# A change to a kernel

A Trainium2 kernel in Tile for eight cores. Each change is traced through the code before it is run; then its result is given, and at the end why.

## The inputs

From the reference program:

~~~python
D_MODEL = 1024
BATCH = 1
SEQ = 512
DEPTH = 1
HEAD_DIM = 64
N_MIX_HEADS = D_MODEL // HEAD_DIM
HEADS_PER_MIXER = N_MIX_HEADS // 4
GROUP_WIDTH = HEADS_PER_MIXER * HEAD_DIM
Q_BLOCK = 128
MOBA_BLOCK = 256
MOBA_TOPK = 3
MLA_Q_RANK = D_MODEL // 4
MLA_KV_RANK = D_MODEL // 8
MLA_NOPE = HEAD_DIM
MLA_ROPE = HEAD_DIM // 2
MLA_V = HEAD_DIM
ROPE_THETA = 10000.0
DILATED_BRANCHES = ((128, 1), (512, 4), (2048, 16))
SWA_WINDOW = 128
SWA_KV_HEADS = 2
SWA_KV_WIDTH = SWA_KV_HEADS * HEAD_DIM
D_FF = 4 * D_MODEL
EPS = 1e-6
NEG = -1e30
COL_WIDTHS = (GROUP_WIDTH, GROUP_WIDTH, GROUP_WIDTH,
              MLA_Q_RANK, MLA_KV_RANK, MLA_ROPE,
              GROUP_WIDTH, GROUP_WIDTH, GROUP_WIDTH,
              GROUP_WIDTH, SWA_KV_WIDTH, SWA_KV_WIDTH)
IN_COLS = sum(COL_WIDTHS)
kernel_name = "hybrid_parallel_moba_mla_dilated_swa"
_drawn_inputs = setup_float32
def setup_float32(seed: int = 0) -> dict:
    key = jax.random.key(0)
    ks = jax.random.split(key, 24)
    f = jnp.float32
    H = HEADS_PER_MIXER
    w = lambda k, shape, fan_in: jax.random.normal(k, shape, f) * (fan_in ** -0.5)
    g = lambda k, shape: 1.0 + 0.02 * jax.random.normal(k, shape, f)
    return {
        "x": jax.random.normal(ks[0], (BATCH, SEQ, D_MODEL), f),
        "attn_norm_g": g(ks[1], (DEPTH, D_MODEL)),
        "w_in": w(ks[2], (DEPTH, D_MODEL, IN_COLS), D_MODEL),
        "moba_q_g": g(ks[3], (DEPTH, HEAD_DIM)),
        "moba_k_g": g(ks[4], (DEPTH, HEAD_DIM)),
        "mla_qlat_g": g(ks[5], (DEPTH, MLA_Q_RANK)),
        "mla_kvlat_g": g(ks[6], (DEPTH, MLA_KV_RANK)),
        "mla_w_uq": w(ks[7], (DEPTH, MLA_Q_RANK, H * (MLA_NOPE + MLA_ROPE)), MLA_Q_RANK),
        "mla_w_ukv": w(ks[8], (DEPTH, MLA_KV_RANK, H * (MLA_NOPE + MLA_V)), MLA_KV_RANK),
        "mla_q_g": g(ks[9], (DEPTH, MLA_NOPE + MLA_ROPE)),
        "mla_k_g": g(ks[10], (DEPTH, MLA_NOPE + MLA_ROPE)),
        "dil_q_g": g(ks[11], (DEPTH, HEAD_DIM)),
        "dil_k_g": g(ks[12], (DEPTH, HEAD_DIM)),
        "swa_q_g": g(ks[13], (DEPTH, HEAD_DIM)),
        "swa_k_g": g(ks[14], (DEPTH, HEAD_DIM)),
        "swa_sinks": 0.5 * jax.random.normal(ks[15], (DEPTH, H), f),
        "group_out_g": g(ks[16], (DEPTH, 4, GROUP_WIDTH)),
        "w_o": w(ks[17], (DEPTH, D_MODEL, D_MODEL), D_MODEL),
        "mlp_norm_g": g(ks[18], (DEPTH, D_MODEL)),
        "w_up": w(ks[19], (DEPTH, D_MODEL, D_FF), D_MODEL),
        "w_down": w(ks[20], (DEPTH, D_FF, D_MODEL), D_FF),
    }
def setup_float32(seed=0):
    import zlib
    import numpy as np
    out = dict(_drawn_inputs(seed))
    spreads = {}
    factors = {'moba_q_g': 8.0,
     'moba_k_g': 8.0,
     'mla_qlat_g': 7.415,
     'mla_kvlat_g': 4.609,
     'mla_q_g': 6.94,
     'mla_k_g': 7.186,
     'dil_q_g': 8.0,
     'dil_k_g': 8.0,
     'swa_q_g': 8.0,
     'swa_k_g': 8.0,
     'swa_sinks': 8.0,
     'group_out_g': 3.773,
     'mlp_norm_g': 3.826}
    for name, (base, spread) in spreads.items():
        noise = np.random.default_rng([zlib.crc32(name.encode()), seed]).standard_normal(out[name].shape)
        drawn = base * np.exp(spread * noise) if base else spread * noise
        out[name] = __import__('jax').numpy.asarray(drawn.astype(out[name].dtype))
    for name, factor in factors.items():
        out[name] = (out[name] * factor).astype(out[name].dtype)
    return out
def setup_inputs():
    return {k: jnp.asarray(v).astype(jnp.bfloat16) for k, v in setup_float32(0).items()}
~~~

## The kernel

This version passes the check below. Lines that stand in the diff are not repeated here, as marked.

~~~python
import numpy as np
import ml_dtypes
from contextlib import ExitStack
from concourse import mybir, bass
BF = mybir.dt.bfloat16
F16 = mybir.dt.float16
F32 = mybir.dt.float32
I32 = mybir.dt.int32
ACT = mybir.ActivationFunctionType
ALU = mybir.AluOpType
AXL = mybir.AxisListType
G8 = [list(range(8))]
EPS = 1e-6
NEG = -1e30
bf16 = ml_dtypes.bfloat16
def input_shard_spec():
    ab = ("core_a", "core_b")
    al = ("core_a", "core_b", "hbm")
    return {
        "mla_w_uq": (None, None, ab),
        "mla_w_ukv": (None, None, ab),
        "swa_sinks": (None, ab),
        "w_up": (None, None, al),
        "w_down": (None, al, None),
    }
def _consts():
    idx = np.arange(1, 13, dtype=np.float32).reshape(4, 3)
    slopes = np.exp2(-8.0 * idx / 12).astype(np.float32)
    i = np.arange(128)
    pos = np.arange(512).astype(np.float32)
    q, k = i[:, None], i[None, :]
    tri = np.where(k <= q, 0.0, NEG)
    prev = np.where(k > q, 0.0, NEG)
    dil = np.zeros((128, 512))
    for d in range(4):
        rel = q - k + d * 128
        c = ((rel <= 128) * 1 + (rel % 4 == 0) * 1 + (rel % 16 == 0) * 1) * (rel >= 0)
        dil[:, (3 - d) * 128:(4 - d) * 128] = np.where(c > 0, np.log(np.maximum(c, 1)), NEG)
    inv = 1.0 / (10000.0 ** (np.arange(0, 32, 2, dtype=np.float32) / 32))
    ang = pos[None, :] * inv[:, None]
# ... lines 41 to 47 stand in the diff
            for j in range(3):
# ... lines 49 to 55 stand in the diff
    for t in range(4):
        sel[p, t, t * 16 + p % 16] = 1
    dup = np.zeros((128, 128))
    for r in range(64):
        dup[64 + r, r % 32] = dup[64 + r, 32 + r % 32] = 1
    am = np.concatenate([prev, tri, dup[:, 0:64]], 1)
# ... lines 62 to 72 stand in the diff
    with ExitStack() as st_:
        st_.enter_context(tc.manual_schedule())
        sb = st_.enter_context(tc.sbuf_pool(name="sb", bufs=1))
        wk = st_.enter_context(tc.sbuf_pool(name="wk", bufs=2))
        ps = st_.enter_context(tc.psum_pool(name="ps", bufs=1))
        dma = nc.sync.dma_start
        pdma = nc.gpsimd.dma_start
        identt = sb.tile([128, 128], BF, name="ident")
        nc.scalar.dma_start(out=identt[:], in_=id_d[:, :])
        ident = identt[:]
        xb = sb.tile([128, 4, 1024], BF, name="xb")
        nc.scalar.dma_start(out=xb[:, 0, :], in_=x[0:128, :])
        grA = sb.tile([8, 128], BF, name="grA")
        nc.scalar.dma_start(out=grA[:], in_=ins["attn_norm_g"][0].rearrange("(k p) -> k p", p=128))
# ... lines 87 to 93 stand in the diff
        for m, nm in enumerate(("moba", "dil", "swa")):
            pdma(out=grR[m:m + 1, 0:64], in_=ins[nm + "_q_g"][:, :])
            pdma(out=grR[m:m + 1, 64:128], in_=ins[nm + "_k_g"][:, :])
        pdma(out=grM[0:1, 0:96], in_=ins["mla_q_g"][:, :])
        pdma(out=grM[1:2, 0:96], in_=ins["mla_k_g"][:, :])
        pdma(out=grL[0:8, :], in_=ins["mlp_norm_g"][0].rearrange("(k p) -> k p", p=128))
        gog = ins["group_out_g"][0].rearrange("(m2 bb) (h d) -> m2 bb h d", m2=2, h=4)
        for m2 in range(2):
            for bb in range(2):
                pdma(out=grL[8 + bb * 4:12 + bb * 4, m2 * 64:(m2 + 1) * 64], in_=gog[m2, bb])
        ones = sb.tile([128, 128], BF, name="ones")
        nc.vector.memset(ones[:], 1.0)
        ones = ones[:]
        warm = sb.tile([128, 512], BF, name="warm")
        nc.vector.memset(warm[:], 1.0)
        pid = nc.partition_id()
        h = pid // 2
        b = pid % 2
        xo = sb.tile([64, 1024], BF, name="xo")
        dma(out=xo[:], in_=x.rearrange("(t r a) c -> r t a c", t=4, r=8)[bass.ds(pid, 1)][0])
        wl = sb.tile([128, 8, 448], BF, name="wl")
        for kk in range(2):
            dma(out=wl[:, kk * 4:kk * 4 + 4, 0:416], in_=w_in[:, kk * 4:kk * 4 + 4, 768:1184])
        for i in range(1, 4):
            dma(out=xb[:, i, :], in_=x[i * 128:(i + 1) * 128, :])
        nc.scalar.preload_act_table_set("natural_log_exp_and_others")
        epsc = sb.tile([128, 1], F32, name="epsc")
        nc.vector.memset(epsc[:], EPS)
        bd64 = sb.tile([128, 128], BF, name="bd64")
        nc.vector.memset(bd64[:], 0.0)
        nc.vector.memset(bd64[0:64, 0:64], 1 / 64)
        nc.vector.memset(bd64[64:128, 64:128], 1 / 64)
# ... lines 126 to 135 stand in the diff
            pg_ = ps.tile([128, 16], BF, name="pgf", tag="st", bufs=1)
            o = 0
            for r, k in rows:
                nc.tensor.transpose(pg_[:, o:o + k], r, ident[0:k, 0:k])
                o += k
            nc.vector.tensor_copy(dst, pg_[:, 0:n])
        def dummies(n):
            pw = ps.tile([128, 512], F32, name="pw", tag="st", bufs=1)
            for _ in range(n):
# ... lines 145 to 164 stand in the diff
        soq = soi[:].bitcast(F32)[:, :, 64:66]
        wo = sb.tile([128, 2, 4, 1024], BF, name="wo")
        wu = sb.tile([128, 8, 512], BF, name="wu")
        wd = sb.tile([128, 4, 1024], BF, name="wd")
        gls = sb.tile([128, 384], BF, name="gls")
        def late_loads():
            dma(out=gls[:], in_=gl_d[:, :])
            wod = ins["w_o"][0].rearrange("(m2 bb h d) c -> m2 bb d h c", m2=2, bb=2, h=4)
            for bb in range(2):
                for m2 in range(2):
                    dma(out=wo[m2 * 64:(m2 + 1) * 64, bb], in_=wod[m2, bb])
            dma(out=wu[:], in_=ins["w_up"][0].rearrange("(k p) c -> p k c", p=128))
            dma(out=wd[:], in_=ins["w_down"][0].rearrange("(k p) c -> p k c", p=128))
        def rsq(dst, src, bias=None):
            ln = wk.tile([128, 512], F32, name="ln")
            if bias is None:
                nc.scalar.activation(ln[:], src, ACT.Ln)
# ... lines 182 to 188 stand in the diff
            yield
# ... lines 190 to 229 stand in the diff
            for j in range(nb):
                nc.tensor.transpose(pt[:, j, :], P[:, j * 128:(j + 1) * 128], ident)
# ... lines 232 to 239 stand in the diff
            for j in range(nb):
# ... lines 241 to 246 stand in the diff
        def pipeline(units):
            live = []
            units = list(units)
            while units or live:
                if units:
                    live.insert(0, units.pop(0))
                for u in list(live):
                    if next(u, "end") == "end":
                        live.remove(u)
        def role_a():
            wq = sb.tile([128, 8, 128], BF, name="wqA")
            dma(out=wq[:, :, 0:64], in_=w_in[:, :, bass.ds(h * 64 + 1952, 64)])
            dma(out=wq[:, :, 64:128], in_=w_in[:, :, bass.ds((h // 2) * 64 + 2208, 64)])
            wv = sb.tile([128, 8, 64], BF, name="wvA")
            dma(out=wv[:], in_=w_in[:, :, bass.ds((h // 2) * 64 + 2336, 64)])
            wukv = sb.tile([128, 128], BF, name="wukv")
            dma(out=wukv[:], in_=ins["mla_w_ukv"][0])
            wuq = sb.tile([128, 2, 128], BF, name="wuq")
            dma(out=wuq[:, :, 0:96], in_=ins["mla_w_uq"][0].rearrange("(k p) c -> p k c", p=128))
            am = sb.tile([128, 320], BF, name="am")
            dma(out=am[:], in_=am_d[:, :])
# ... lines 268 to 277 stand in the diff
            nc.gpsimd.tensor_copy(wuq[:, :, 112:128], wuq[:, :, 64:80])
            gr = sb.tile([128, 5], F32, name="gr")
            gains(gr[:], 5, (grM[:], 2), (grR[:], 3))
            gs = sb.tile([128, 2], F32, name="gsA")
            nc.gpsimd.tensor_scalar(gs[0:64, 1:2], gr[0:64, 4:5], 0.125, None, ALU.mult)
            nc.gpsimd.tensor_scalar(gs[:, 0:1], gr[:, 0:1], float(96 ** -0.5), None, ALU.mult)
# ... lines 284 to 343 stand in the diff
            bm = sb.tile([128, 640], BF, name="bm")
# ... lines 345 to 396 stand in the diff
            lno = sb.tile([64, 1], F32, name="lno")
# ... lines 398 to 446 stand in the diff
                role_b()
            identf = sb.tile([128, 128], F32, name="identf")
            nc.gpsimd.tensor_copy(identf[:], ident)
            gsumf = sb.tile([128, 128], F32, name="gsumf")
            nc.gpsimd.tensor_copy(gsumf[:], gls[:, 0:128])
# ... lines 452 to 457 stand in the diff
            nc.vector.tensor_copy(sq1[:].rearrange("p (t m) -> p t m", t=4), r1i[:].bitcast(F32)[:, :, 64:66])
            pg = ps.tile([128, 8], F32, name="pg", tag="st", bufs=1)
            nc.tensor.matmul(pg[:], gsumf[:], sq1[:], start=True, stop=True)
            lg = sb.tile([128, 8], F32, name="lg")
            nc.scalar.activation(lg[:], pg[:], ACT.Ln, bias=epsc[:], scale=1.0 / 256)
            rg = sb.tile([128, 8], F32, name="rg")
            nc.scalar.activation(rg[:], lg[:], ACT.Exp, scale=-0.5)
            dg = sb.tile([128, 8, 128], BF, name="dg")
            pot = ps.tile([128, 4, 128], F32, name="pot", tag="mm", bufs=3)
            for j in range(8):
                t, m2 = j // 2, j % 2
                if j % 4 == 3:
                    nc.scalar.activation(dg[:, j, :], ident, ACT.Copy, scale=rg[:, j:j + 1])
                else:
                    (nc.gpsimd if j % 4 == 2 else nc.vector).tensor_scalar(dg[:, j, :], ident, rg[:, j:j + 1], None, ALU.mult)
                nc.tensor.matmul(pot[m2 * 64:(m2 + 1) * 64, t, :], r1[:, t, m2 * 64:(m2 + 1) * 64], dg[:, j, :], start=True, stop=True)
            oT = sb.tile([128, 2, 4, 64], BF, name="oT")
            for bb in range(2):
                nc.vector.tensor_tensor(
                    oT[:, bb].rearrange("p h (t a) -> p t h a", t=4),
                    pot[:].rearrange("p t (h b a) -> p b t h a", h=4, b=2)[:, 1 - bb],
                    gl[:, 8 + bb * 4:12 + bb * 4].unsqueeze(1).unsqueeze(3).to_broadcast([128, 4, 4, 16]), ALU.mult)
            py = ps.tile([128, 8, 64], F32, name="py", tag="mm", bufs=3)
            xmT = sb.tile([128, 8, 64], F32, name="xmT")
            xs = [sb.tile([128, 4, 64], BF, name="xs%d" % j) for j in range(2)]
            for j in range(2):
                for f in range(j * 4, j * 4 + 4):
                    for bb in range(2):
                        for hh in range(4):
                            nc.tensor.matmul(py[:, f, :], wo[:, bb, hh, f * 128:(f + 1) * 128], oT[:, bb, hh], start=(bb + hh == 0), stop=(bb + hh == 4))
                fs = slice(j * 4, j * 4 + 4)
                nc.vector.tensor_tensor(xmT[:, fs, :], py[:, fs, :], xoT[:, fs, :], ALU.add)
                nc.vector.tensor_tensor(xs[j][:], xmT[:, fs, :], gl[:, j * 4:j * 4 + 4].unsqueeze(2).to_broadcast([128, 4, 64]), ALU.mult)
                inc = cc.remote_dma_broadcast_einops(ev[j][:].rearrange("p r k c -> p r (k c)"), xs[j][:].rearrange("p k c -> p (k c)"), remote_sem=S_[1 + j], repeat="R p f -> S p R f")
                cc.wait_inc(S_[1 + j], inc, acquire=[ev[j][:]])
            uT = sb.tile([128, 4, 512], BF, name="uT")
            tags = (("mm", 3), ("mm", 3), ("o", 2), ("o", 2))
            pus = [ps.tile([128, 512], F32, name="pu%d" % f, tag=tags[f][0], bufs=tags[f][1]) for f in range(4)]
            for kk in range(2):
                for f in range(4):
                    for k in range(kk * 4, kk * 4 + 4):
                        nc.tensor.matmul(pus[f][:].rearrange("p (r c) -> p r c", r=8), wu[:, k, f * 128:(f + 1) * 128], ev[k // 4][:, :, k % 4, :], start=(k == 0), stop=(k == 7))
            for f in range(4):
                ur = wk.tile([128, 512], BF, name="ur")
                nc.scalar.activation(ur[:].rearrange("p (t r a) -> p t r a", t=4, r=8), pus[f][:].rearrange("p (r t a) -> p t r a", r=8, t=4), ACT.Relu)
                nc.vector.tensor_tensor(uT[:, f, :], ur[:], ur[:], ALU.mult)
            sqx = sb.tile([128, 8, 64], BF, name="sqx")
            nc.scalar.activation(sqx[:].rearrange("p k c -> p (k c)"), xmT[:].rearrange("p k c -> p (k c)"), ACT.Square)
            pss = ps.tile([64, 1], F32, name="pss", tag="st", bufs=1)
            for k in range(8):
                nc.tensor.matmul(pss[:], sqx[:, k, :], ones[:, 0:1], start=(k == 0), stop=(k == 7))
            r2 = sb.tile([64, 1], F32, name="r2")
            nc.vector.tensor_scalar(r2[:], pss[:], 1.0 / 1024, EPS, ALU.mult, ALU.add)
            nc.vector.reciprocal(r2[:], r2[:])
            xm = sb.tile([64, 2, 512], F32, name="xm")
            for j in range(2):
                pxm = ps.tile([64, 4, 128], F32, name="pxm", tag="tp", bufs=2)
                for k in range(4):
                    nc.tensor.transpose(pxm[:, k, :], xmT[:, j * 4 + k, :], identf[:])
                nc.scalar.activation(xm[:, j, :], pxm[:].rearrange("p k c -> p (k c)"), ACT.Copy)
            pf = [ps.tile([64, 512], F32, name="pf%d" % j, tag="o", bufs=2) for j in range(2)]
            for t in range(4):
                part = wk.tile([128, 1024], BF, name="part", bufs=4)
                for hf in range(2):
                    pd = ps.tile([128, 512], F32, name="pd", tag="mm", bufs=3)
                    for f in range(4):
                        nc.tensor.matmul(pd[:], uT[:, f, t * 128:(t + 1) * 128], wd[:, f, hf * 512:(hf + 1) * 512], start=(f == 0), stop=(f == 3))
                    if hf == 0:
                        nc.vector.tensor_copy(part[:, 0:512], pd[:])
                    else:
                        nc.scalar.activation(part[:, 512:1024], pd[:], ACT.Copy)
                inc = cc.remote_dma_broadcast_einops(r3[t][:], part[:], remote_sem=S_[3 + t], rearrange="R (S a) c -> S (R a) c")
                cc.wait_inc(S_[3 + t], inc, acquire=[r3[t][:]])
            for t in range(4):
                for hf in range(2):
                    nc.tensor.matmul(pf[hf][:], sel[:, t, :], r3[t][:, hf * 512:(hf + 1) * 512], start=(t == 0), stop=(t == 3))
            fo = sb.tile([64, 1024], BF, name="fo")
            for hf in range(2):
                nc.vector.scalar_tensor_tensor(fo[:, hf * 512:(hf + 1) * 512], pf[hf][:], r2[:], xm[:, hf, :], ALU.mult, ALU.add)
            inc = cc.remote_dma_broadcast_einops(fa[:], fo[:], remote_sem=S_[7], repeat="R (t a) c -> S (R a) t c", sizes={"t": 4})
            cc.wait_inc(S_[7], inc, acquire=[fa[:]])
            for t in range(4):
                dma(out=out[t * 128:(t + 1) * 128, :], in_=fa[:, t, :])
~~~

## The check

Each version is built for the chip and then run in the instruction-level simulator with its race detector on. The run must end, and the outputs must be finite and agree with the reference within bounds. A version can fail by a data race, a semaphore race, a deadlock, NaN or inf, wrong values, a read of memory that it has not written, or a refusal by the build. The simulator fills memory that was never written with NaN and refuses most reads of bytes that still belong to an earlier tile. Tile gives a tile its slot at its first write; tiles of one tag take their slots in the order in which the code first writes them, while other ready work may be reordered; a deadlock over slots is found when the kernel is built. The race detector takes semaphore waits and drains, with what follows from them, as order. Queue order serves between TensorE's matmuls and transposes, except in the row-tile case below; on another engine it does not order a compute instruction's write after an earlier compute instruction's read, whatever the distance. It also counts as data races, when nothing orders them, two engines on one PSUM bank and 32-partition quadrant, reads included; two matmuls from different row tiles of one tiling mode into one bank and quadrant; and two Pool instructions in which different Q7 cores both read or both write the same 16 partitions, the cores being counted from each operand's start partition. A wait on an engine's compute instruction covers its earlier compute instructions. Most reads of SBUF or PSUM bytes last written under another tensor's name are refused, padding included.

## Change 1, to the kernel above

~~~diff
--- before.py
+++ after.py
@@ -41,7 +41,8 @@
     c, s = np.cos(ang), np.sin(ang)
     cs = np.concatenate([c, c, -s, s], 0).astype(np.float32)
     al = np.zeros((4, 9, 512), np.float32)
-    sl = np.zeros((4, 128, 4), np.float32)
+    ks = np.zeros((4, 6, 513), np.float32)
+    qs = np.ones((4, 6, 512), np.float32)
     for h in range(4):
         for m in range(3):
             v = (slopes[h, m] * pos).astype(np.float32)
@@ -49,7 +50,8 @@
                 hi = v.astype(np.float16).astype(np.float32)
                 al[h, m * 3 + j] = hi
                 v = v - hi
-        sl[h] = (slopes[h, 2] * pos).reshape(4, 128).T
+        ks[h, 0:3, 0:512] = qs[h, 3:6] = al[h, 6:9]
+        ks[h, 3:6, 512] = 1
     p = np.arange(128)
     g = (p[:, None] % 32 == p[None, :] % 32) * 1.0
     sel = np.zeros((128, 4, 64))
@@ -62,11 +64,11 @@
     bm = np.concatenate([tri, dil], 1)
     gl = np.concatenate([g, sel.reshape(128, 256)], 1)
     return (np.eye(128).astype(bf16), am.astype(bf16), bm.astype(bf16), gl.astype(bf16),
-            cs, al.astype(np.float16), sl)
+            cs, al[:, 0:6].astype(np.float16), ks.astype(np.float16), qs.astype(np.float16))
 def kernel(tc, ins, outs):
     nc = tc.nc
     out = outs[0][0]
-    id_d, am_d, bm_d, gl_d, cs_d, al_d, sl_d = [
+    id_d, am_d, bm_d, gl_d, cs_d, al_d, ks_d, qs_d = [
         nc.inline_tensor(a, name="kc%d" % i) for i, a in enumerate(_consts())]
     x = ins["x"][0]
     w_in = ins["w_in"][0].rearrange("(k p) c -> p k c", p=128)
@@ -87,7 +89,7 @@
         grK = sb.tile([3, 128], BF, name="grK")
         grR = sb.tile([3, 128], BF, name="grR")
         grM = sb.tile([2, 128], BF, name="grM")
-        sk = sb.tile([128, 1], BF, name="sk")
+        sk = sb.tile([65, 1], BF, name="sk")
         grL = sb.tile([16, 128], BF, name="grL")
         pdma(out=grK[0:1, :], in_=ins["mla_kvlat_g"][:, :])
         pdma(out=grK[1:3, :], in_=ins["mla_qlat_g"][0].rearrange("(k p) -> k p", p=128))
@@ -126,10 +128,11 @@
         ones96 = sb.tile([128, 128], BF, name="ones96")
         nc.vector.memset(ones96[:], 0.0)
         nc.vector.memset(ones96[0:96], 1.0)
-        latS = sb.tile([128, 4, 64], F16, name="latS")
-        nc.vector.memset(latS[0:64, 3, :], 0.0)
-        kT = [sb.tile([67, 512], F16, name="kT%d" % m) for m in range(2)]
-        qT = [sb.tile([67, 512], F16, name="qT%d" % m) for m in range(2)]
+        latSi = sb.tile([128, 4, 32], I32, name="latS")
+        latS = latSi[:].bitcast(F16)
+        nc.vector.memset(latSi[0:64, 3, :], 0)
+        kT = [sb.tile([70, 513], F16, name="kT%d" % m) for m in range(2)]
+        qT = [sb.tile([70, 512], F16, name="qT%d" % m) for m in range(2)]
         for m in range(2):
             nc.vector.memset(qT[m][64:67], 1.0)
         def gains(dst, n, *rows):
@@ -145,20 +148,25 @@
                 nc.tensor.matmul(pw[:], ones, warm[:], start=True, stop=True)
         ga = sb.tile([128, 8], F32, name="ga")
         xg = sb.tile([128, 8, 4, 128], F16, name="xg")
-        ssx = sb.tile([128, 4], F32, name="ssx")
-        ee = sb.tile([128, 4], F32, name="ee")
-        lnx = sb.tile([128, 4], F32, name="lnx")
         rx = sb.tile([128, 4], F32, name="rx")
-        dE = sb.tile([128, 4, 128], BF, name="dE")
-        dE2 = dE[:].rearrange("p b c -> p (b c)")
+        def row_stats():
+            lt = latAi[:].bitcast(BF)
+            prx = ps.tile([128, 4], F32, name="prx", tag="st", bufs=1)
+            d3 = sb.tile([3, 512], BF, name="d3")
+            nc.gpsimd.tensor_copy(d3[:].rearrange("p (t r a) -> p t r a", t=4, r=8), lt[0:3, :, 3, :].rearrange("p r (t a) -> p t r a", t=4))
+            for i in range(4):
+                nc.tensor.matmul(prx[:, i:i + 1], d3[:, i * 128:(i + 1) * 128], ones[0:3, 0:1], start=True, stop=True)
+            lnx = sb.tile([128, 4], F32, name="lnx")
+            nc.scalar.activation(lnx[:], prx[:], ACT.Ln)
+            nc.scalar.activation(rx[:], lnx[:], ACT.Exp, scale=-0.5)
+            return d3
+        e3 = sb.tile([3, 128], BF, name="e3")
+        nc.vector.memset(e3[:], EPS)
         def x_T(i):
             tp = ps.tile([128, 8, 128], BF, name="tp", tag="tp", bufs=2)
             for k in range(8):
                 nc.tensor.transpose(tp[:, k, :], xb[:, i, k * 128:(k + 1) * 128], ident)
             nc.vector.tensor_tensor(xg[:, :, i, :], tp[:], ga[:].unsqueeze(2).to_broadcast([128, 8, 128]), ALU.mult)
-        def x_sq(i):
-            junk = wk.tile([128, 1024], BF, name="junk")
-            nc.scalar.activation(junk[:], xb[:, i, :], ACT.Square, accum_out=ssx[:, i:i + 1])
         xk = lambda k: xg[:, k].rearrange("p b c -> p (b c)")
         soi = sb.tile([128, 4, 66], I32, name="soi")
         so = soi[:].bitcast(BF)
@@ -182,7 +190,7 @@
             else:
                 nc.scalar.activation(ln[:], src, ACT.Ln, bias=bias)
             nc.scalar.activation(dst, ln[:], ACT.Exp, scale=-0.5)
-        def qk_pass(w, gq, gk, qT, kT):
+        def qk_pass(w, gq, gk, qT, kT, d3):
             pqk = ps.tile([128, 512], F32, name="pqk", tag="mm", bufs=3)
             for k in range(8):
                 nc.tensor.matmul(pqk[:], w[:, k, :], xk(k), start=(k == 0), stop=(k == 7))
@@ -190,40 +198,42 @@
             sqm = wk.tile([128, 512], BF, name="sq", tag="sq", bufs=3)
             nc.scalar.activation(sqm[:], pqk[:], ACT.Square)
             st = ps.tile([128, 512], F32, name="st", tag="st", bufs=1)
-            nc.tensor.matmul(st[:], ones, dE2, start=True, stop=False)
+            nc.tensor.matmul(st[:], e3[:], d3[:], start=True, stop=False)
             nc.tensor.matmul(st[:], bd64[:], sqm[:], start=False, stop=True)
             ri = wk.tile([128, 512], F32, name="rinv", tag="rinv")
             rsq(ri[:], st[:])
-            nc.vector.scalar_tensor_tensor(kT[0:64], pqk[64:128], gk, ri[64:128], ALU.mult, ALU.mult)
+            nc.vector.scalar_tensor_tensor(kT[0:64, 0:512], pqk[64:128], gk, ri[64:128], ALU.mult, ALU.mult)
             nc.vector.scalar_tensor_tensor(qT[0:64], pqk[0:64], gq, ri[0:64], ALU.mult, ALU.mult)
             yield
-        def v_rows(vt, wv, i):
-            pv = ps.tile([128, 64], F32, name="pv", tag="o", bufs=2)
-            for k in range(8):
-                nc.tensor.matmul(pv[:], xg[:, k, i, :], wv(k), start=(k == 0), stop=(k == 7))
-            nc.scalar.activation(vt, pv[:], ACT.Copy, scale=rx[:, i:i + 1])
-        def unit(m, t, qT, kT, vt, lo, mask, sink=None):
+        def v_rows(vt, wv):
+            pv = ps.tile([128, 4, 64], F32, name="pv", tag="o", bufs=2)
+            for i in range(4):
+                for k in range(8):
+                    nc.tensor.matmul(pv[:, i, :], xg[:, k, i, :], wv(k), start=(k == 0), stop=(k == 7))
+            nc.vector.tensor_tensor(vt, pv[:], rx[:].unsqueeze(2).to_broadcast([128, 4, 64]), ALU.mult)
+        def unit(m, t, qT, kT, vt, lo, mask, sink=False, rq=None):
             n = (t + 1 - lo) * 128
+            e = n + sink
             S = ps.tile([128, 512], F32, name="S", tag="mm", bufs=3)
             qs = qT[:, t * 128:(t + 1) * 128]
-            if mask.shape[-1] < n:
-                d = n - mask.shape[-1]
+            d = max(n - mask.shape[-1], 0)
+            if d:
                 nc.tensor.matmul(S[:, 0:d], qs, kT[:, lo * 128:lo * 128 + d], start=True, stop=True)
-            else:
-                d = 0
             nc.tensor.matmul(S[:, d:n], qs, kT[:, lo * 128 + d:(t + 1) * 128], start=True, stop=False)
             nc.tensor.matmul(S[:, d:n], ident, mask[:, mask.shape[-1] - (n - d):], start=False, stop=True)
+            if sink:
+                nc.tensor.matmul(S[:, n:e], qs, kT[:, 512:513], start=True, stop=True)
             yield
             nm = wk.tile([128, 1], F32, name="nm", bufs=4)
-            nc.vector.tensor_reduce(nm[:], S[:, 0:n], AXL.X, ALU.max, negate=True)
-            if sink is not None:
-                nc.vector.tensor_tensor(nm[:], nm[:], sink[1][:, t:t + 1], ALU.min)
+            nc.vector.tensor_reduce(nm[:], S[:, 0:e], AXL.X, ALU.max, negate=True)
+            if rq is not None:
+                nc.vector.tensor_tensor(nm[:], nm[:], rq[:, t:t + 1], ALU.mult)
             P = wk.tile([128, 512], BF, name="P", bufs=3)
             l = wk.tile([128, 1], F32, name="l", bufs=4)
-            nc.scalar.activation(P[:, 0:n], S[:, 0:n], ACT.Exp, bias=nm[:], accum_out=l[:])
-            if sink is not None:
-                es = wk.tile([128, 1], F32, name="es", bufs=4)
-                nc.scalar.activation(es[:], nm[:], ACT.Exp, bias=sink[0][:, t:t + 1])
+            if rq is not None:
+                nc.scalar.activation(P[:, 0:e], S[:, 0:e], ACT.Exp, bias=nm[:], scale=rq[:, t:t + 1], accum_out=l[:])
+            else:
+                nc.scalar.activation(P[:, 0:e], S[:, 0:e], ACT.Exp, bias=nm[:], accum_out=l[:])
             yield
             pt = ps.tile([128, 4, 128], BF, name="pt", tag="tp", bufs=2)
             nb = n // 128
@@ -232,8 +242,6 @@
             PT = wk.tile([128, 4, 128], BF, name="PT", bufs=3)
             nc.vector.tensor_copy(PT[:, 0:nb, :], pt[:, 0:nb, :])
             rl = wk.tile([128, 1], F32, name="rl", bufs=4)
-            if sink is not None:
-                nc.vector.tensor_tensor(l[:], l[:], es[:], ALU.add)
             nc.vector.reciprocal(rl[:], l[:])
             yield
             po = ps.tile([128, 64], F32, name="po", tag="o", bufs=2)
@@ -241,6 +249,7 @@
                 nc.tensor.matmul(po[:], PT[:, j, :], vt(lo + j), start=(j == 0), stop=(j == nb - 1))
             ov = so[:, t, m * 64:(m + 1) * 64]
             nc.scalar.activation(ov, po[:], ACT.Copy, scale=rl[:])
+            yield
             j2 = wk.tile([128, 64], BF, name="j2")
             nc.vector.scalar_tensor_tensor(j2[:], ov, 1.0, ov, ALU.mult, ALU.mult, accum_out=soq[:, t, m:m + 1])
             yield
@@ -268,10 +277,9 @@
             tri, prevtri, dup = am[:, 128:256], am[:, 0:256], am[:, 256:320]
             cs = sb.tile([128, 512], F32, name="cs")
             dma(out=cs[64:128], in_=cs_d[:, :])
-            dma(out=kT[0][64:67, :], in_=al_d[bass.ds(h, 1)][0][6:9, :])
-            sinkc = sb.tile([128, 4], F32, name="sinkc")
-            dma(out=sinkc[:], in_=sl_d[bass.ds(h, 1)][0])
-            dma(out=sk[:], in_=ins["swa_sinks"][0:1, :].to_broadcast([128, 1]))
+            dma(out=kT[0][64:70, :], in_=ks_d[bass.ds(h, 1)][0])
+            dma(out=qT[0][64:70, :], in_=qs_d[bass.ds(h, 1)][0])
+            dma(out=sk[64:65, :], in_=ins["swa_sinks"][0:1, :])
             nc.gpsimd.tensor_copy(grM[:, 96:112], grM[:, 80:96])
             nc.gpsimd.tensor_copy(grM[:, 112:128], grM[:, 64:80])
             nc.gpsimd.tensor_copy(wuq[:, :, 96:112], wuq[:, :, 80:96])
@@ -284,60 +292,57 @@
             gk1 = sb.tile([128, 1], F32, name="gk1")
             nc.gpsimd.memset(gk1[64:128], 1.0)
             nc.gpsimd.tensor_copy(gk1[0:64], gr[0:64, 1:2])
-            skf = sb.tile([128, 4], F32, name="skf")
-            nc.gpsimd.tensor_scalar(skf[:], sinkc[:], sk[:, 0:1], None, ALU.add)
-            nsk = sb.tile([128, 4], F32, name="nsk")
-            nc.gpsimd.tensor_scalar(nsk[:], skf[:], -1.0, None, ALU.mult)
+            nc.gpsimd.tensor_copy(kT[0][64:65, 512:513], sk[64:65, :])
             csg = sb.tile([128, 512], F32, name="csg")
             nc.vector.tensor_scalar(csg[64:128], cs[64:128], gr[64:128, 1:2], None, ALU.mult)
             lat = lambda c, lo=0, hi=128: latA[lo:hi, :, c, :].rearrange("p r (t a) -> p t r a", t=4)
             o4 = lambda ap: ap.rearrange("p (t r a) -> p t r a", t=4, r=8)
             kvn = sb.tile([128, 512], F16, name="kvn")
-            nc.gpsimd.tensor_copy(o4(kvn[:]), lat(0))
-            gate()
-            late_loads()
-            krc = sb.tile([128, 512], F16, name="krc")
-            nc.vector.tensor_tensor(o4(krc[64:128]), lat(3, 64), o4(csg[64:128]), ALU.mult)
-            sqk = wk.tile([128, 512], BF, name="sq", tag="sq", bufs=3)
-            nc.scalar.activation(o4(sqk[64:96]), lat(3, 64, 96), ACT.Square, scale=float(96 ** -0.5))
             pn = ps.tile([128, 512], F32, name="pn", tag="mm", bufs=3)
             nc.tensor.matmul(o4(pn[0:64, :]), wukv[:, 0:64], lat(0), start=True, stop=True)
             pq = ps.tile([128, 512], F32, name="pq", tag="mm", bufs=3)
             for j in range(2):
                 nc.tensor.matmul(o4(pq[:]), wuq[:, j, :], lat(1 + j), start=(j == 0), stop=(j == 1))
+            sqk = wk.tile([128, 512], BF, name="sq", tag="sq", bufs=3)
+            nc.scalar.activation(o4(sqk[64:96]), lat(3, 64, 96), ACT.Square, scale=float(96 ** -0.5))
             nc.scalar.activation(sqk[0:64], pn[0:64], ACT.Square, scale=float(96 ** -0.5))
+            krc = sb.tile([128, 512], F16, name="krc")
+            nc.vector.tensor_tensor(o4(krc[64:128]), lat(3, 64), o4(csg[64:128]), ALU.mult)
+            d3 = row_stats()
+            nc.gpsimd.tensor_copy(o4(kvn[:]), lat(0))
+            gate()
+            late_loads()
             sqq = wk.tile([128, 512], BF, name="sq", tag="sq", bufs=3)
             nc.scalar.activation(sqq[:], pq[:], ACT.Square, scale=float(96 ** -0.5))
-            qk = qk_pass(wq, gs[0:64, 1:2], gr[64:128, 4:5], qT[0], kT[0])
-            next(qk)
-            nc.tensor.matmul(pn[64:128, :], dup[64:128, :], krc[64:128], start=True, stop=True)
+            qTm = sb.tile([128, 512], F16, name="qTm")
+            nc.vector.scalar_tensor_tensor(qTm[64:128], pq[64:128], gs[64:128, 0:1], cs[64:128], ALU.mult, ALU.mult)
+            nc.vector.tensor_scalar(qTm[0:64], pq[0:64], gs[0:64, 0:1], None, ALU.mult)
             st = ps.tile([128, 512], F32, name="st", tag="st", bufs=1)
             nc.tensor.matmul(st[:], ones96[0:96], sqk[0:96], start=True, stop=True)
+            nc.tensor.matmul(pn[64:128, :], dup[64:128, :], krc[64:128], start=True, stop=True)
+            qk = qk_pass(wq, gs[0:64, 1:2], gr[64:128, 4:5], qT[0], kT[0], d3)
+            next(qk)
             rk = wk.tile([128, 512], F32, name="rinv", tag="rinv")
             rsq(rk[:], st[:], bias=epsc[:])
             kTm = sb.tile([128, 512], F16, name="kTm")
             nc.vector.scalar_tensor_tensor(kTm[:], pn[:], gk1[:], rk[:], ALU.mult, ALU.mult)
-            st = ps.tile([128, 512], F32, name="st", tag="st", bufs=1)
-            nc.tensor.matmul(st[:], ones96[:], sqq[:], start=True, stop=True)
+            prq = ps.tile([128, 4], F32, name="prq", tag="o", bufs=2)
+            for i in range(4):
+                nc.tensor.matmul(prq[:, i:i + 1], sqq[:, i * 128:(i + 1) * 128], ones96[:, 0:1], start=True, stop=True)
+            lnq = sb.tile([128, 4], F32, name="lnq")
+            nc.scalar.activation(lnq[:], prq[:], ACT.Ln, bias=epsc[:])
+            rq = sb.tile([128, 4], F32, name="rq")
+            nc.scalar.activation(rq[:], lnq[:], ACT.Exp, scale=-0.5)
             pvm = ps.tile([128, 4, 64], F32, name="pvm", tag="o", bufs=2)
             for i in range(4):
                 nc.tensor.matmul(pvm[:, i, :], kvn[:, i * 128:(i + 1) * 128], wukv[:, 64:128], start=True, stop=True)
             vm = sb.tile([128, 4, 64], BF, name="vm")
             nc.vector.tensor_copy(vm[:], pvm[:])
-            rq = wk.tile([128, 512], F32, name="rinv", tag="rinv")
-            rsq(rq[:], st[:], bias=epsc[:])
-            qTm = sb.tile([128, 512], F16, name="qTm")
-            uqr = sb.tile([128, 512], F32, name="uqr")
-            nc.vector.scalar_tensor_tensor(uqr[64:128], pq[64:128], gs[64:128, 0:1], rq[64:128], ALU.mult, ALU.mult)
-            nc.vector.tensor_tensor(qTm[64:128], uqr[64:128], cs[64:128], ALU.mult)
-            nc.vector.scalar_tensor_tensor(qTm[0:64], pq[0:64], gs[0:64, 0:1], rq[0:64], ALU.mult, ALU.mult)
             next(qk)
             vt = sb.tile([128, 4, 64], BF, name="vtA")
-            def fill(i):
-                v_rows(vt[:, i], lambda k: wv[:, k], i)
-                yield
-            pipeline([x_ for t in range(4) for x_ in (unit(0, t, qTm, kTm, lambda j: vm[:, j, :], 0, tri), fill(t))]
-                     + [unit(1, t, qT[0], kT[0], lambda j: vt[:, j, :], max(t - 1, 0), prevtri, (skf, nsk)) for t in range(4)])
+            v_rows(vt[:], lambda k: wv[:, k])
+            pipeline([unit(0, t, qTm, kTm, lambda j: vm[:, j, :], 0, tri, rq=rq) for t in range(4)]
+                     + [unit(1, t, qT[0], kT[0], lambda j: vt[:, j, :], max(t - 1, 0), prevtri, sink=True) for t in range(4)])
         def role_b():
             wq = [sb.tile([128, 8, 128], BF, name="wqB%d" % m) for m in range(2)]
             wv = sb.tile([128, 8, 2, 64], BF, name="wvB")
@@ -345,52 +350,45 @@
             for m, o in enumerate((0, 1184)):
                 dma(out=wq[m][:, :, 0:64], in_=w_in[:, :, bass.ds(h * 64 + o, 64)])
                 dma(out=wq[m][:, :, 64:128], in_=w_in[:, :, bass.ds(h * 64 + o + 256, 64)])
-                dma(out=kT[m][64:67, :], in_=al_d[bass.ds(h, 1)][0][m * 3:m * 3 + 3, :])
+                dma(out=kT[m][64:67, 0:512], in_=al_d[bass.ds(h, 1)][0][m * 3:m * 3 + 3, :])
                 dma(out=wv[:, :, m, :], in_=w_in[:, :, bass.ds(h * 64 + o + 512, 64)])
                 if m == 0:
                     dma(out=bm[:], in_=bm_d[:, :])
-            gate()
-            late_loads()
             gr = sb.tile([128, 3], F32, name="grB")
             gains(gr[:], 3, (grR[:], 3))
             gs = sb.tile([64, 2], F32, name="gsB")
             nc.gpsimd.tensor_scalar(gs[:], gr[0:64, 0:2], 0.125, None, ALU.mult)
-            vt = sb.tile([128, 4, 2, 64], BF, name="vtB")
-            qk = [qk_pass(wq[m], gs[:, m:m + 1], gr[64:128, m:m + 1], qT[m], kT[m]) for m in range(2)]
+            d3 = row_stats()
+            vt = sb.tile([128, 2, 4, 64], BF, name="vtB")
+            qk = [qk_pass(wq[m], gs[:, m:m + 1], gr[64:128, m:m + 1], qT[m][0:67], kT[m][0:67, 0:512], d3) for m in range(2)]
             next(qk[0])
             next(qk[0])
-            for i in range(4):
-                v_rows(vt[:, i, 0, :], lambda k: wv[:, k, 0, :], i)
+            gate()
+            late_loads()
+            v_rows(vt[:, 0], lambda k: wv[:, k, 0, :])
             next(qk[1])
             next(qk[1])
-            def fill(i):
-                v_rows(vt[:, i, 1, :], lambda k: wv[:, k, 1, :], i)
-                yield
-            pipeline([x_ for t in range(4) for x_ in (unit(0, t, qT[0], kT[0], lambda j: vt[:, j, 0, :], 0, bm[:, 0:128]), fill(t))]
-                     + [unit(1, t, qT[1], kT[1], lambda j: vt[:, j, 1, :], 0, bm[:, 128:640]) for t in range(4)])
+            v_rows(vt[:, 1], lambda k: wv[:, k, 1, :])
+            pipeline([unit(m, t, qT[m][0:67], kT[m][0:67, 0:512], lambda j, m=m: vt[:, m, j, :], 0, bm[:, 0:128] if m == 0 else bm[:, 128:640])
+                      for m in range(2) for t in range(4)])
         def gate():
             nc.gpsimd.tensor_copy(wo[0:1, 0, 0, 0:1], latA[0:1, 0, 0, 0:1])
         r1i = sb.tile([128, 4, 66], I32, name="r1i")
         r1 = r1i[:].bitcast(BF)
-        latA = sb.tile([128, 8, 4, 64], F16, name="latA")
+        latAi = sb.tile([128, 8, 4, 32], I32, name="latA")
+        latA = latAi[:].bitcast(F16)
         ev = [sb.tile([128, 8, 4, 64], BF, name="ev%d" % j) for j in range(2)]
         r3 = [sb.tile([128, 1024], BF, name="r3_%d" % t) for t in range(4)]
         fa = sb.tile([128, 4, 1024], BF, name="fa")
-        with tc.collective(replica_groups=G8, shared_outs=[latA[:], r1i[:], ev[0][:], ev[1][:], fa[:]] + [r[:] for r in r3], sems=9) as cc:
+        with tc.collective(replica_groups=G8, shared_outs=[latAi[:], r1i[:], ev[0][:], ev[1][:], fa[:]] + [r[:] for r in r3], sems=9) as cc:
             S_ = list(cc.sems)
-            dummies(8)
+            dummies(4)
             gains(ga[:], 8, (grA[:], 8))
-            x_T(0)
-            x_sq(0)
             pxo = ps.tile([128, 8, 64], BF, name="pxo", tag="tp", bufs=2)
             for k in range(8):
                 nc.tensor.transpose(pxo[:, k, :], xo[:, k * 128:(k + 1) * 128], ident[0:64, 0:64])
             xgo = sb.tile([128, 8, 64], F16, name="xgo")
             nc.vector.tensor_tensor(xgo[:], pxo[:], ga[:].unsqueeze(2).to_broadcast([128, 8, 64]), ALU.mult)
-            for kk in range(2):
-                ks = slice(kk * 4, kk * 4 + 4)
-                nc.vector.tensor_copy(wl[:, ks, 416:432], wl[:, ks, 400:416])
-                nc.vector.tensor_copy(wl[:, ks, 432:448], wl[:, ks, 384:400])
             junk = wk.tile([128, 1024], BF, name="junk")
             sso = sb.tile([64, 1], F32, name="sso")
             nc.scalar.activation(junk[0:64], xo[:], ACT.Square, accum_out=sso[:])
@@ -398,49 +396,55 @@
             nc.scalar.activation(lno[:], sso[:], ACT.Ln, bias=epsc[0:64], scale=1.0 / 1024)
             rxo = sb.tile([64, 3], F32, name="rxo")
             nc.scalar.activation(rxo[:, 2:3], lno[:], ACT.Exp, scale=-0.5)
+            ms = sb.tile([64, 2], F32, name="ms")
+            m3 = sb.tile([64, 3], BF, name="m3")
+            nc.gpsimd.tensor_scalar(ms[:, 0:1], sso[:], 1.0 / 1024, EPS, ALU.mult, ALU.add)
+            for j in range(3):
+                nc.gpsimd.tensor_copy(m3[:, j:j + 1], ms[:, 0:1])
+                if j < 2:
+                    nc.gpsimd.tensor_copy(ms[:, 1:2], m3[:, j:j + 1])
+                    nc.gpsimd.tensor_tensor(ms[:, 0:1], ms[:, 0:1], ms[:, 1:2], ALU.subtract)
+            cpw = lambda kk: [nc.vector.tensor_copy(wl[:, kk * 4:kk * 4 + 4, o:o + 16], wl[:, kk * 4:kk * 4 + 4, i:i + 16]) for o, i in ((416, 400), (432, 384))]
+            x_T(0)
+            cpw(0)
             nc.vector.tensor_scalar(rxo[:, 0:1], rxo[:, 2:3], float(128 ** -0.5), None, ALU.mult)
             nc.vector.tensor_scalar(rxo[:, 1:2], rxo[:, 2:3], float(256 ** -0.5), None, ALU.mult)
             dl = sb.tile([64, 3, 64], F16, name="dl")
             nc.vector.tensor_scalar(dl[:, 2, :], ident[0:64, 0:64], rxo[:, 2:3], None, ALU.mult)
             glt = sb.tile([128, 3], F32, name="glt")
             gains(glt[:], 3, (grK[:], 3))
+            cpw(1)
+            dummies(2)
             plat = ps.tile([64, 448], F32, name="plat", tag="mm", bufs=3)
             for k in range(8):
                 nc.tensor.matmul(plat[:], xgo[:, k, :], wl[:, k, :], start=(k == 0), stop=(k == 7))
+            latr = sb.tile([64, 448], F16, name="latr")
+            nc.vector.tensor_copy(latr[:], plat[:])
             ssl = sb.tile([64, 2], F32, name="ssl")
             jl = sb.tile([64, 256], BF, name="jl")
-            nc.scalar.activation(jl[:, 0:128], plat[:, 256:384], ACT.Square, scale=rxo[:, 0:1], accum_out=ssl[:, 0:1])
-            nc.scalar.activation(jl[:], plat[:, 0:256], ACT.Square, scale=rxo[:, 1:2], accum_out=ssl[:, 1:2])
-            latr = sb.tile([64, 448], F16, name="latr")
-            nc.vector.tensor_copy(latr[:], plat[:])
+            nc.scalar.activation(jl[:, 0:128], latr[:, 256:384], ACT.Square, scale=rxo[:, 0:1], accum_out=ssl[:, 0:1])
+            nc.scalar.activation(jl[:], latr[:, 0:256], ACT.Square, scale=rxo[:, 1:2], accum_out=ssl[:, 1:2])
             lnl = sb.tile([64, 2], F32, name="lnl")
             nc.scalar.activation(lnl[:], ssl[:], ACT.Ln, bias=epsc[0:64])
             rl_ = sb.tile([64, 2], F32, name="rl_")
             nc.scalar.activation(rl_[:], lnl[:], ACT.Exp, scale=-0.5)
-            xoT = sb.tile([128, 8, 64], BF, name="xoT")
-            nc.vector.tensor_copy(xoT[:], pxo[:])
+            plt = ps.tile([128, 4, 64], F32, name="plt", tag="o", bufs=2)
+            nc.tensor.matmul(plt[0:3, 3, :], m3[:], ident[0:64, 0:64], start=True, stop=True)
+            nc.tensor.matmul(plt[64:128, 3, :], latr[:, 384:448], dl[:, 2, :], start=True, stop=True)
+            x_T(1)
+            dummies(3)
             for j in range(2):
                 nc.vector.tensor_scalar(dl[:, j, :], ident[0:64, 0:64], rl_[:, j:j + 1], rxo[:, 2:3], ALU.mult, ALU.mult)
-            x_sq(1)
-            dummies(4)
-            plt = ps.tile([128, 4, 64], F32, name="plt", tag="o", bufs=2)
-            nc.tensor.matmul(plt[64:128, 3, :], latr[:, 384:448], dl[:, 2, :], start=True, stop=True)
             nc.tensor.matmul(plt[:, 0, :], latr[:, 256:384], dl[:, 0, :], start=True, stop=True)
             for j in range(2):
                 nc.tensor.matmul(plt[:, 1 + j, :], latr[:, j * 128:(j + 1) * 128], dl[:, 1, :], start=True, stop=True)
-            nc.vector.tensor_copy(latS[64:128, 3, :], plt[64:128, 3, :])
+            nc.scalar.activation(latSi[:].bitcast(BF)[0:3, 3, :], plt[0:3, 3, :], ACT.Copy)
+            nc.scalar.activation(latS[64:128, 3, :], plt[64:128, 3, :], ACT.Copy)
             nc.vector.tensor_tensor(latS[:, 0:3, :], plt[:, 0:3, :], glt[:].unsqueeze(2).to_broadcast([128, 3, 64]), ALU.mult)
-            inc = cc.remote_dma_broadcast_einops(latA[:].rearrange("p r k c -> p r (k c)"), latS[:].rearrange("p k c -> p (k c)"), remote_sem=S_[8], repeat="R p f -> S p R f")
-            cc.wait_inc(S_[8], inc, acquire=[latA[:]])
-            x_T(1)
+            inc = cc.remote_dma_broadcast_einops(latAi[:].rearrange("p r k c -> p r (k c)"), latSi[:].rearrange("p k c -> p (k c)"), remote_sem=S_[8], repeat="R p f -> S p R f")
+            cc.wait_inc(S_[8], inc, acquire=[latAi[:]])
             for i in (2, 3):
                 x_T(i)
-                x_sq(i)
-            nc.scalar.activation(lnx[:], ssx[:], ACT.Ln, bias=epsc[:], scale=1.0 / 1024)
-            nc.scalar.activation(rx[:], lnx[:], ACT.Exp, scale=-0.5)
-            nc.gpsimd.tensor_scalar(ee[:], ssx[:], EPS / 1024, EPS * EPS, ALU.mult, ALU.add)
-            for i in range(4):
-                nc.gpsimd.tensor_scalar(dE[:, i, :], ident, ee[:, i:i + 1], None, ALU.mult)
             with tc.If(b == 0) as cmp:
                 role_a()
             with cmp.Else():
@@ -452,6 +456,11 @@
             gl = sb.tile([128, 16], F32, name="gl")
             gains(gl[:], 16, (grL[:], 16))
             sel = gls[:, 128:384].rearrange("p (t c) -> p t c", t=4)
+            pxo = ps.tile([128, 8, 64], BF, name="pxo", tag="tp", bufs=2)
+            for k in range(8):
+                nc.tensor.transpose(pxo[:, k, :], xo[:, k * 128:(k + 1) * 128], ident[0:64, 0:64])
+            xoT = sb.tile([128, 8, 64], BF, name="xoT")
+            nc.vector.tensor_copy(xoT[:], pxo[:])
             inc = cc.remote_dma_broadcast_einops(r1i[:], soi[:], remote_sem=S_[0], rearrange="R (S a) t f -> S (R a) t f")
             cc.wait_inc(S_[0], inc, acquire=[r1i[:]])
             sq1 = sb.tile([128, 8], F32, name="sq1")
~~~

### Trace

1. Hunks in order.
 - `_consts`: `sl` becomes `ks` (4,6,513) and `qs` (4,6,512).
 - Return and unpack: eight constants, `al` cut to six rows.
 - `sk` becomes [65,1].
 - `latS` is an F16 view of I32 `latSi`; `kT` grows to [70,513], `qT` to [70,512].
 - `row_stats` (tag "st") and `e3` replace `ssx`, `ee`, `lnx`, `dE`; `x_sq` goes.
 - `qk_pass` uses `e3`/`d3` and writes `kT[0:64, 0:512]`.
 - `v_rows` fills a four-block PSUM tile (tag "o").
 - `unit` gains a sink column in `S` and `P`, a scale `rq`, and one more yield.
 - `role_a`: new DMAs into rows 64:70, `sk` to column 512, reordered statistics, `prq` in tag "o".
 - `role_b`: slices to 67 rows and 512 columns; `vtB` re-laid.
 - Collective: `latAi` in I32; `m3` is transposed into `plt[0:3, 3, :]`.
 - `xoT` moves after the roles, with a second `pxo`.

2. Constant shapes. `ks[h, 0:3, 0:512] = qs[h, 3:6] = al[h, 6:9]` has (3,512) on every side. `ks[h, 3:6, 512] = 1` is one column. For keys 0 to 511, rows 64:67 of K carry the slope terms against ones in Q, and rows 67:70 are zero. For key 512, rows 67:70 are one against Q's slope-times-position rows, and row 64 is to hold the sink. Eight arrays are returned and eight names unpacked. The arithmetic on rows 64:70 is coherent.

3. Row statistics through the gathered latent. Is rows 0:3 of slice 3 written before it is sent? `nc.vector.memset(latSi[0:64, 3, :], 0)` covers rows 0 to 63. `nc.scalar.activation(latSi[:].bitcast(BF)[0:3, 3, :], plt[0:3, 3, :], ACT.Copy)` then writes three rows, the next Copy writes rows 64:128, and the `tensor_tensor` writes slices 0:3. All 128 rows of four slices are filled. The view is taken of `latSi` itself, so the owner's name is kept. `row_stats` reads `lt[0:3, :, 3, :]` after `cc.wait_inc(S_[8], inc, acquire=[latAi[:]])`. Closed.

4. Values of `m3`. Column 0 is bf16 of the mean square plus EPS, column 1 the bf16 of the remainder, column 2 the next remainder. For j = 0 and 1, `ms[:, 1:2]` takes the rounded value back and subtracts it; j = 2 stops after the copy. Three bf16 pieces hold an fp32 value closely, and `ones[0:3, 0:1]` sums them. In `qk_pass`, `e3` times `d3` gives EPS times that sum, which is the old EPS·(ss/1024 + EPS). The values agree.

5. `plt` in one bank. The matmul into `plt[0:3, 3, :]` has K = 64 from partition 0, and so has the one into `plt[64:128, 3, :]`. A later `start=True` into `plt[:, 0, :]` clears written-bits over the bank but not data, as the Trainium skill's PSUM page states, and every group here is one matmul. Nothing is lost, and the ScalarE and VectorE readers of this one tile are ordered by Tile.

6. Slots in `role_a`. Tag "mm": `pn`, `pq`, `pqk` take three. Tag "st" in written order: `prx`, the K `st`, then `qk_pass`'s `st` on the second `next(qk)`; each is released by a Ln written before the following tile. Tag "o": `prq`, `pvm`, `pv`, with `prq` released by `lnq`. The first `S` needs an "mm" slot: `pq` is freed by `sqq` and the two `qTm` writes, all earlier. Tag "sq": `sqk`, `sqq`, `sqm` fit three. No cycle appears.

7. `unit` without the sink. `rq` is positive, so min(−max)·rq is the negated scaled maximum; the Exp takes the same `rq` as scale. With `tri` of width 128, masked entries are −1e30 scaled, still vanishing. `d` for t = 0 is 0, for t = 3 is 384. `e` equals `n` with `sink=False`. Closed.

8. `unit` with the sink. For m = 1, t = 0: lo = 0, n = 128, e = 129. For t = 1 and t = 3: n = 256, e = 257. The added matmul is `nc.tensor.matmul(S[:, n:e], qs, kT[:, 512:513], start=True, stop=True)`. Here `qT` and `kT` come from `unit(1, t, qT[0], kT[0], ...)`, unsliced, so the contraction runs over all 70 rows. Who writes column 512 of `kT[0]`?
 - `dma(out=kT[0][64:70, :], in_=ks_d[bass.ds(h, 1)][0])` writes rows 64 to 69.
 - `nc.gpsimd.tensor_copy(kT[0][64:65, 512:513], sk[64:65, :])` writes row 64.
 - `qk_pass` writes `kT[0:64, 0:512]`, ending at column 511.
 - The setup loop has only `nc.vector.memset(qT[m][64:67], 1.0)`, which touches `qT`.
 No line writes `kT[0][0:64, 512]`. Every line naming `kT` is in the diff or the printed part, the skipped ranges being the diff's own hunks.

9. Could those rows be ignored? The other operand, `qT[0][0:64]`, holds real query values, and even a zero there would not mask a NaN. 64 of the 70 stationary-by-moving products per query use bytes that no instruction wrote. The simulator holds NaN there, and this is an unwritten read at the first sink matmul, t = 0, on every core with b = 0. If it went on, `S[:, 128:129]` would be NaN, then `l` and all of head group 1.

10. Remaining places. `role_b` slices `kT[m][0:67, 0:512]`, so it never meets column 512. `qT[0][64:70]` is overwritten by DMA after the memset, an order Tile tracks. `sk[64:65]` is written by DMA and read on the same partition by Pool. The moved `xoT` rebuilds its own `pxo` from `xo` before `py` needs it. None of these fails.

11. Forecast. One fault is found and it is met on every schedule: the sink matmul takes 64 unwritten rows of `kT[0]` column 512. NaN is the consequence, but the first event is the read of never-written SBUF, so a refusal for an unwritten read is expected, with NaN as the alternative name.

Verdict before the run: it reads memory that it has not written, or goes out of bounds (chance of passing: 3 in 100).

### Result

The version read memory that it had not written, or went out of bounds.

~~~text
concourse.bass_interp.WorkerFailure: Worker process crashed during simulation: 1 (exit code 1), 3 (exit code 1), 5 (exit code 1), 7 (exit code 1)
Worker 1 raised RuntimeError: Attempt to read data for sbuf tensor kT0_162 (id: 22) accessed memory that's partially uninitialized
(The other workers' errors are in this exception's `raised`, and on stderr.)
~~~

## Trying a fix

The read of `kT0` met bytes never written; the message names neither instruction nor range. Steps 8 and 9 found one such read: nothing writes `kT[0][0:64, 512]`, which the sink matmul `kT[:, 512:513]` takes over 70 rows. That is in `role_a`, on even `pid`. The workers named are 1, 3, 5 and 7; if worker numbers are `pid`, they ran `role_b`, which step 10 cleared. There the widened tiles leave column 512 and rows 67:70 of `kT[m]` unwritten, and rows 67:70 of `qT[m]`. The printed slices stop at 67 and 512, so a read there would have to come from more than the slice names. The change's widening set off both cases. A repair has to define the whole of the widened tiles before either arm; the setup loop is common to both, and zeros add nothing to the sink product.

~~~diff
--- before.py
+++ after.py
@@ -135,5 +135,6 @@
         qT = [sb.tile([70, 512], F16, name="qT%d" % m) for m in range(2)]
         for m in range(2):
-            nc.vector.memset(qT[m][64:67], 1.0)
+            nc.vector.memset(kT[m][:], 0.0)
+            nc.vector.memset(qT[m][64:70], 1.0)
         def gains(dst, n, *rows):
             pg_ = ps.tile([128, 16], BF, name="pgf", tag="st", bufs=1)
~~~

Each byte of `kT` is written before both arms, and with the rows that `qk_pass` and the DMAs fill, so is each byte of `qT` that is read. The later DMAs, the Pool copy and the `qk_pass` writes overwrite the memsets in an order Tile tracks. No tile or slot is added. The risk is a second fault behind this one, in the sink column's values or another new tile, since the odd worker numbers are not fully explained. Chance of passing: 77 in 100.

The patched version passed the check.

The run confirms that the memsets close the fault (not run on a chip). By the printed lines only rows 0:64 of column 512 of `kT[0]` needed a write. The try's "A repair has to define the whole of the widened tiles" is false: no printed line of `role_b` reads column 512 or rows 67:70, so only the first case is a fault. `kT[1]` gains nothing from the wider memsets. They put the DMAs into `kT` rows 64 and up behind VectorE.

## Why change 1 failed

The rule, from the check's text and the message, is that most reads of SBUF bytes that were never written are refused. A matmul reads every row of its contraction, whatever the other operand holds there. The original `kT` had 512 columns, all filled by `qk_pass` and the slope DMA, and the sink went through `skf`, `nsk` and `es`, so no such column existed.

With zeros in rows 0:64 the logit is the sink plus slope times position. By the code's arithmetic a chip would be harmed too (not run): leftover SBUF bytes times real queries would enter the maximum and the sum.

The trace in hindsight. The forecast was right, by the right cause. Step 8 decided it by listing every writer of column 512, and step 9 followed it to the refusal; both hold. Step 6's list for tag "st" is incomplete: `gains(gr[:], 5, ...)` in `role_a` writes a `pgf` tile of that tag before `prx`, released by its `tensor_copy` and not by a Ln; this causes no cycle.

Step 9's "every core with b = 0" matches the count of four failed workers, but they carry odd numbers. How worker numbers map to `partition_id` is not printed; by its printed slices `role_b` does not read column 512, so the numbers do not move the fault there. The refusal came before any NaN was reported, which settles step 11's alternative. The patched version's pass shows no other failure of this check behind the first.

To carry over. When a change folds a per-row term into a matmul by adding a column to an operand, list the writers of that column over the whole contraction range, including the rows that the old producer's narrower slice no longer covers.
